# A change to a kernel

A Trainium2 kernel in raw Bass. Each change is traced through the code before it is run; then its result is given, and at the end why.

## The inputs

From the reference program:

~~~python
D_MODEL = 1024
BATCH = 1
SEQ = 256
DEPTH = 1
HEAD_DIM = 64
DIFF_HEADS = 4
DIFF_V_DIM = 2 * HEAD_DIM
DSA_HEADS = 4
DSA_LATENT = 128
DSA_V_DIM = 64
IDX_HEADS = 8
IDX_DIM = 32
DSA_TOPK_MAX = 256
MOBA_HEADS = 4
MOBA_BLOCK = 256
MOBA_TOPK_MAX = 3
N_BUCKETS = 32
MAX_DISTANCE = 128
N_BIAS_HEADS = DIFF_HEADS + DSA_HEADS + MOBA_HEADS
D_FF = 4 * D_MODEL
Q_BLOCK = 128
MOBA_Q_CHUNK = 32
EPS = 1e-6
A_Q = DIFF_HEADS * 2 * HEAD_DIM
A_K = DIFF_HEADS * 2 * HEAD_DIM
A_V = DIFF_HEADS * DIFF_V_DIM
B_Q = DSA_HEADS * DSA_LATENT
B_KV = DSA_LATENT
B_IQ = IDX_HEADS * IDX_DIM
B_IK = IDX_DIM
B_IW = IDX_HEADS
C_QKV = MOBA_HEADS * HEAD_DIM
G_COLS = 3 * D_MODEL
SPLIT_SIZES = (A_Q, A_K, A_V, B_Q, B_KV, B_IQ, B_IK, B_IW, C_QKV, C_QKV, C_QKV, G_COLS)
IN_COLS = A_Q + A_K + A_V + B_Q + B_KV + B_IQ + B_IK + B_IW + 3 * C_QKV + G_COLS
DEPTH_2 = 2
EXPAND = 2
D_MIX = EXPAND * D_MODEL
D_CONV = D_MIX // 2
D_RET = D_MIX - D_CONV
CONV_GROUPS = 8
CONV_K = 3
RET_HEADS = 8
def setup_inputs(seed=0):
    out = dict(first_inputs(seed))
    for name, value in second_inputs(seed + 1).items():
        if name != "x":
            out[name + "_2"] = value
    return out
def setup_inputs(seed=0):
    import zlib
    import numpy as np
    out = dict(_drawn_inputs(seed))
    spreads = {}
    factors = {'gate_b': 8.0, 'diff_subln': 3.589, 'dsa_kv_norm': 5.648}
    for name, (base, spread) in spreads.items():
        noise = np.random.default_rng([zlib.crc32(name.encode()), seed]).standard_normal(out[name].shape)
        drawn = base * np.exp(spread * noise) if base else spread * noise
        out[name] = __import__('jax').numpy.asarray(drawn.astype(out[name].dtype))
    for name, factor in factors.items():
        out[name] = (out[name] * factor).astype(out[name].dtype)
    return out
~~~

## The kernel

This version passes the check below. Parts that the changes do not touch are left out, as marked.

~~~python
import math
from contextlib import ExitStack
import numpy as np
import concourse.bass as bass
from concourse import mybir
F32 = mybir.dt.float32
F32R = mybir.dt.float32r
I32 = mybir.dt.int32
ALU = mybir.AluOpType
ACT = mybir.ActivationFunctionType
AX = mybir.AxisListType
P = 128
D = 1024
T = 256
KC = D // P
QT = T // P
HD = 64
# ... lines 18 to 24 left out
N_BUCKETS = 32
# ... lines 26 to 31 left out
U_WO = U_BR + 8
U_F1 = U_WO + 8
U_F2 = U_F1 + 32
# ... lines 35 to 37 left out
O_BR = U_BR
O_WO = O_BR + 24
O_F1 = O_WO + 8
O_F2 = O_F1 + 32
# ... lines 42 to 47 stand in the diff
C_C = 21
SCALE1, SHIFT1, GATE1, SHIFT2, SCALE2, GATE2 = range(6)
COLS = {}
_at = 0
for _name, _n in (("c", 8), ("ada_b", 48), ("norm_mix", 8), ("gate_b", 24), ("subln", 1), ("kv_norm", 1),
                  ("norm_mlp", 8), ("norm_final", 8), ("pre", 16), ("post", 16), ("conv", 48), ("freq", 2)):
# ... lines 54 to 56 left out
def lin(g, per, const):
    return const if g is None else g * per + const
# ... lines 59 to 74 left out
def _build(nc, ctx, xT, weights, ada, cols, dl, relb, onehot, ident_d, flip_d, cmask_d, decay, positions, w_uv, out):
    def tile_in(stack, name, shape, dt=F32):
        return stack.enter_context(nc.sbuf_tensor(name, shape, dt))
    def keep(name, shape, dt=F32):
        return tile_in(ctx, name, shape, dt)
    def sem(name):
        return ctx.enter_context(nc.semaphore(name))
    x = keep("x", [P, KC, T])
    u_hi = keep("u_hi", [P, KC, T], F32R)
    u_lo = keep("u_lo", [P, KC, T], F32R)
    raw = keep("raw", [P, RAW_PAIRS, 2 * KC * P])
    w_hi = keep("w_hi", [P, SLOTS, KC * P], F32R)
    w_lo = keep("w_lo", [P, SLOTS, KC * P], F32R)
# ... lines 88 to 214 left out
    o_out = p3("o_out", [P, KC, T])
    ph3.close()
    tab_d = nc.dram_tensor("tab_scratch", [12, 3 * P], F32, kind="Internal").ap()
    mm = [ctx.enter_context(nc.psum_tensor(f"mm{i}", [P, 512], F32)) for i in range(4)]
    ps_s = [ctx.enter_context(nc.psum_tensor(f"ps_s{i}", [P, 512], F32)) for i in range(2)]
    ps_t = ctx.enter_context(nc.psum_tensor("ps_t", [P, 512], F32))
    ps_o = ctx.enter_context(nc.psum_tensor("ps_o", [P, 512], F32))
    names = """ident_in tab_in dl_in pos_in start_pool pool_own raw_in0 raw_in1 raw_in2 raw_in3 small_in x_in tab_out bias_in flip_done bias_ready decay_in stored
        hi_ready lo_pool lo_dve unit_done part_done taken0 taken1 taken2 taken3
        ada_in0 ada_in1 ada_in2 ada_in3 mod_done mod_ready
        ones_ready act_own dve_own start_act start_dve tab_done tab_evac
        x_squared stat_done var_ready rstd_ready t_ready uhi_ready ulo_ready
        iw_tr iw_ready idx_done relu_ready idx_used kv_squared kv_stat kv_var kv_rstd kvT_ready kv_tr kv_tok_ready
        s_done s_taken max_ready exp_ready p_ready t_done pt_ready o_done o_taken vt_done vt_ready
# ... lines 229 to 238 stand in the diff
    ada_in = [S[f"ada_in{i}"] for i in range(4)]
    def col(name, i=0):
        return vec[:, COLS[name] + i:COLS[name] + i + 1]
    maps = []
# ... lines 243 to 250 left out
    norm_at = {c + 2: r for c, r in s_at.items()}
    t_at = {c + 3: r for c, r in s_at.items()}
    o_at = {c + 4: r for c, r in s_at.items()}
    SUB_AT = {17 + 3 * h: h for h in range(NH)}
# ... lines 255 to 262 stand in the diff
        if n < 8:
            return (ada_raw if n % 4 < 2 else ada_more)[:, n % 2, :], n % 4, n // 4 + 1
        return ada_raw[:, n % 2, :], n % 2, n // 2 - 1
    def ada_load(eng, n):
        dst, q, _ = ada_slot(n)
        if n >= 4:
            eng.wait_ge(S["ada_used"], 2 * n - (6 if n < 8 else 2))
        eng.dma_start(dst, ada[n]).then_inc(ada_in[q], 16)
    @block.sync
    def _(sp):
        sp.dma_start(vec[:, :], cols).then_inc(S["small_in"], 16)
        sp.dma_start(relb_s[:, :], relb).then_inc(S["tab_in"], 16)
        sp.dma_start(hot[:, :], onehot).then_inc(S["tab_in"], 16)
        sp.dma_start(dlb[:, :], bass.AP(dl.tensor, 0, [[0, P], [1, 4 * HD]])).then_inc(S["dl_in"], 16)
        sp.dma_start(pos_i[:, :], bass.AP(positions.tensor, 0, [[0, P], [1, T]])).then_inc(S["pos_in"], 16)
        def load(g, p):
            src = weights[p] if g is None else weights[bass.ds(g * 4 + p, 1)].rearrange("o p n -> p (o n)")
            if p >= RAW_PAIRS:
                n = 2 * p - 2 * RAW_PAIRS + 2
                sp.wait_ge(S["lo_pool"], lin(g, 8, n))
                if n % 4 == 0:
                    sp.wait_ge(S["lo_dve"], lin(g, 8, n))
            both = 2 * p + 1 < UNITS
            width = (2 if both else 1) * KC * P
            sp.dma_start(raw[:, p % RAW_PAIRS, 0:width], src[:, 0:width]).then_inc(raw_in[p % RAW_PAIRS], 16)
        sp.dma_start(ident[:, :], ident_d).then_inc(S["ident_in"], 16)
        for n in range(8):
            ada_load(sp, n)
            if n == 3:
                sp.dma_start(x[:, :, :], xT).then_inc(S["x_in"], 16)
        for p in range(4):
            load(None, p)
        n_loops = (UNITS // 2 - 4) // 4
        with sp.Fori(0, n_loops) as g:
            for i in range(4):
# ... lines 298 to 307 stand in the diff
            if c % 4 == 3:
                return
            pool.wait_ge(S["hi_ready"], lin(g, 8, c + 1))
            if c >= SLOTS:
                pool.wait_ge(S["unit_done"], lin(g, 8, c - SLOTS + 1))
            r = raw[:, (c // 2) % RAW_PAIRS, (c % 2) * KC * P:(c % 2 + 1) * KC * P]
            s = c % SLOTS
            nc.gpsimd.tensor_tensor(w_lo[:, s, :], r, w_hi[:, s, :].bitcast(F32), ALU.subtract)\
                .then_inc(S["lo_pool"], 2 if c % 4 == 2 else 1)
        own = Chain(pool, S["pool_own"])
        G = nc.gpsimd
        G.memset(ones[:, :], 1.0).then_inc(S["ones_ready"], 1)
        pool.wait_ge(S["dl_in"], 16)
        for e in range(2):
            G.tensor_tensor(dlp[:, e * HD:(e + 1) * HD], dlb[:, 2 * e * HD:(2 * e + 1) * HD],
# ... lines 323 to 325 left out
        own(G.tensor_copy(pos_f[:, :], pos_i[:, :]))
        for e in range(2):
            own(G.tensor_scalar(ang[:, e, :], pos_f[:, :], col("freq", e), None, ALU.mult))
        big = 12582912.0
        own(G.tensor_scalar(turns[:, :, :], ang[:, :, :], 1.0 / (2 * math.pi), big, ALU.mult, ALU.add))
        own(G.tensor_scalar(turns[:, :, :], turns[:, :, :], big, None, ALU.subtract))
        for cst in TWO_PI_PARTS:
            own(G.tensor_scalar(part_turn[:, :, :], turns[:, :, :], cst, None, ALU.mult))
            own(G.tensor_tensor(ang[:, :, :], ang[:, :, :], part_turn[:, :, :], ALU.subtract))
        G.tensor_scalar(ang[:, :, :], ang[:, :, :], PI_BELOW, -PI_BELOW, ALU.min, ALU.max)\
            .then_inc(S["start_pool"], 1)
        pool.wait_ge(S["start_act"], 4)
        own(G.tensor_tensor(cosT[:, :], cosT[:, :], cosT[:, :], ALU.mult))
        own(G.tensor_scalar(cosT[:, :], cosT[:, :], -2.0, 1.0, ALU.mult, ALU.add))
# ... lines 340 to 346 left out
                low(None, c)
        def u_lows(m):
            for k in range(1, KC, 2):
# ... lines 350 to 362 stand in the diff
            s = c % SLOTS
            per_c, per_o = turn
            pe.wait_ge(S["hi_ready"], lin(g, per_c, c + 1))
            pe.wait_ge(S["lo_dve" if c % 4 == 3 else "lo_pool"], lin(g, per_c, c + 1))
            per = KC // parts
            for q in range(parts):
                oo = o + q
                if first and oo >= 4:
                    pe.wait_ge(taken[oo % 4], lin(g, per_o, oo // 4))
                for k in range(per):
                    t = q * per + k
                    if ready is not None:
                        ready(k, t)
                    dst = mm[oo % 4][:, 0:T]
                    wh = w_hi[:, s, t * P:(t + 1) * P]
                    wl = w_lo[:, s, t * P:(t + 1) * P]
                    a, b = (first and k == 0), (last and k == per - 1)
                    nc.tensor.matmul(dst, wh, rhs_hi(k), start=a, stop=False)
# ... lines 381 to 386 stand in the diff
                pe.wait_ge(S[last[0]], last[1])
                last[:] = name, count
            return wait
# ... lines 390 to 395 left out
        def mod_columns(m, n):
            pe.wait_ge(S["ada_used"], KC * (n + 1))
            t_wait("mod_ready", n + 1)
            for j in range(KC):
                i = nc.tensor.matmul(ps_t[:, 496 + j:497 + j], ada_acc[:, j * P:(j + 1) * P], ones[:, 0:1],
                                     start=True, stop=True)
            i.then_inc(S["mod_done"], 1)
        def spread(n):
            pe.wait_ge(S["diag_ready"], DIAGS[n])
            o_wait(*SPREAD_USED[n])
            e = 1 if n == 2 else 0
            nc.tensor.matmul(ps_o[:, 0:T], ones[:, :], diag[:, 2 * e:2 * e + 2, :], start=True, stop=True)\
                .then_inc(S["rstd_ready"], 1)
            if n == 2:
                pe.wait_ge(S["diag_ready"], DIAGS[n] + 1)
                t_wait("x3_ready", KC)
                nc.tensor.matmul(ps_t[:, 0:T], ones[:, :], diag[:, 0:2, :], start=True, stop=True)\
                    .then_inc(S["r1_ready"], 1)
        mod_columns(0, 0)
        pe.wait_ge(S["x_squared"], 1)
        o_wait("var_ready", 1)
        for t in range(QT):
            for k in range(KC):
                i = nc.tensor.matmul(ps_o[:, t:t + 1], x_sq[:, k, t * P:(t + 1) * P], ones[:, 0:1],
# ... lines 420 to 423 left out
        def iw_transpose():
            pe.wait_ge(taken[C_IW % 4], 1)
# ... lines 426 to 437 left out
        def index_scores(n):
            t, hh = n // 4, n % 4
            if n == 0:
                for c in (C_IQ, C_IQ + 1, C_IK):
                    pe.wait_ge(taken[c % 4], c // 4 + 1)
# ... lines 443 to 462 left out
        def v_transpose(n):
            kind, h = vt_users[n]
            c = C_A + 3 * h + 2 if kind == "a" else C_C + 3 * h + 2
            pe.wait_ge(taken[c % 4], c // 4 + 1)
# ... lines 467 to 478 left out
        def scores(r):
            kind, h = heads[r]
            last_c = {"a": C_A + 3 * h + 1, "b": C_BQ + h, "c": C_C + 3 * (h // 2) + 1}[kind]
            for c in (last_c - 1, last_c):
                pe.wait_ge(taken[c % 4], c // 4 + 1)
# ... lines 484 to 500 left out
        def outputs(r):
# ... lines 502 to 505 left out
            if kind == "a":
                v, dst = v_tok[:, h, :, :], ps_o[:, 0:T]
            elif kind == "b":
                v, dst = kv_tok[:, :, :], ps_o[:, 0:T]
            else:
                e = h % 2
                v, dst = cv_tok[:, h // 2, :, e * HD:(e + 1) * HD], ps_o[e * HD:(e + 1) * HD, 0:T]
            nc.tensor.matmul(dst, v[:, 0, :], pt[:, 0:T], start=True, stop=False)
            nc.tensor.matmul(dst[:, P:T], v[:, 1, :], pt[:, T:T + P], start=False, stop=True)\
                .then_inc(S["o_done"], 1)
        def up_values(h):
            pe.wait_ge(S["o_taken"], NH + h + 1)
            t_wait("uv_taken", h + 1)
            dst = ps_t[HD * (h % 2):HD * (h % 2) + HD, 0:T]
            nc.tensor.matmul(dst, wuv[:, h, :], o_mid[:, :], start=True, stop=True).then_inc(S["uv_done"], 1)
        def subln_stat(h):
            pe.wait_ge(S["osq_ready"], h + 1)
            o_wait("ovar_ready", h + 1)
            nc.tensor.matmul(ps_o[:, 0:T], ones[:, :], o_var[:, h, :], start=True, stop=True)\
                .then_inc(S["ostat_done"], 1)
        def u_ready(m):
            def wait(k, t):
                if m < 2:
                    pe.wait_ge(S["ulo_ready"], KC * m + k + 1)
                elif k % 2:
                    pe.wait_ge(S["ulo_pool"], KC // 2 * (m - 2) + k // 2 + 1)
                else:
                    pe.wait_ge(S["ulo_ready"], KC * 2 + KC // 2 * (m - 2) + k // 2 + 1)
            return wait
# ... lines 535 to 541 stand in the diff
                bias_flip(FLIP_AT[c])
            if 4 <= c <= 11:
                index_scores(c - 4)
            if c == 5:
# ... lines 546 to 550 left out
            if c in MOD_AT:
                mod_columns(MOD_AT[c], MOD_AT[c])
# ... lines 553 to 563 left out
        for n, (kind, q) in enumerate(BR_UNITS):
# ... lines 565 to 572 left out
            unit(None, U_BR + n, o, lambda k: src_hi[:, k, :], lambda k: src_lo[:, k, :], parts=parts)
            o += parts
        for j in range(KC):
            unit(None, U_WO + j, O_WO + j, lambda k: m_hi[:, k, :], lambda k: m_lo[:, k, :],
                 ready=(lambda k, t: pe.wait_ge(S["ml_ready"], k + 1)) if j == 0 else None)
        def norm_stat(n, two=False):
            pe.wait_ge(S["sq_used"], SQ_ADDED[n] + KC - 1)
            pe.wait_ge(S["sq_ready"], SQ_BASE[n] + KC)
            o_wait("var_ready", n + 1)
            for e in range(2 if two else 1):
                for t in range(QT):
                    col_, tok = ps_o[:, 2 * e + t:2 * e + t + 1], slice(t * P, (t + 1) * P)
                    nc.tensor.matmul(col_, acc[:, e, tok], ones[:, 0:1], start=True, stop=False)
                    i = nc.tensor.matmul(col_, sq[:, 1, e, tok], ones[:, 0:1], start=False, stop=True)
# ... lines 587 to 598 stand in the diff
                for q in range(4):
                    unit(g, U_F2 + 4 * j + q, O_F2 + j, lambda k: h_hi[:, q * KC + k, :],
                         lambda k: h_lo[:, q * KC + k, :], first=q == 0, last=q == 3, turn=(16, 1))
        norm_stat(2, two=True)
        for l in range(LAYERS):
            uA = U_LAYER + LAYER_UNITS * l
            oA = O_LAYER + LAYER_OUTS * l
            def v_tr(g, o, H, h):
                pe.wait_ge(taken[o % 4], lin(g, 2, o // 4 + 1))
# ... lines 608 to 622 left out
            def ret_out(g, H, h):
# ... lines 624 to 631 left out
                    pe.wait_ge(S["ret_taken"], lin(g, 2, H + h))
                nc.tensor.matmul(ps_o[:, 0:T], vtr[:, h % 2, 0, :], sdec[:, h % 2, 0:T], start=True, stop=False)
                nc.tensor.matmul(ps_o[:, P:T], vtr[:, h % 2, 1, :], sdec[:, h % 2, T:T + P], start=False, stop=True)\
                    .then_inc(S["ro_done"], 1)
# ... lines 636 to 642 stand in the diff
                        head_stat(g, H // 2 - 1)
                    if i == 3:
                        ret_scores(g, H, 0)
                    if i == 4:
                        v_tr(g, o0 + 3, H, 1)
# ... lines 648 to 653 left out
            def head_stat(g, n):
# ... lines 655 to 657 left out
                elif g is None:
# ... lines 659 to 661 left out
                nc.tensor.matmul(ps_o[:, :], ones[:, :], src, start=True, stop=True).then_inc(S["rstat_done"], 1)
# ... lines 663 to 665 left out
            for i in range(8):
                unit(None, uA + 32 + i, oA + 32 + i, uh, ul)
                if i == 0:
                    head_stat(None, 4 * l + 3)
            with pe.Fori(0, 3) as g:
                for i in range(8):
                    unit(g, uA + 40 + i, oA + 40 + i, uh, ul)
# ... lines 673 to 682 left out
            if l + 1 < LAYERS:
                for j in range(KC):
# ... lines 685 to 688 left out
                    i.then_inc(S["sq_summed"], 1)
                spread(4)
    @block.scalar
    def _(act):
        own = Chain(act, S["act_own"])
        A = nc.scalar.activation
        def high(g, c):
# ... lines 696 to 698 left out
            if c >= SLOTS:
                act.wait_ge(S["unit_done"], lin(g, 8, c - SLOTS + 1))
            r = raw[:, (c // 2) % RAW_PAIRS, (c % 2) * KC * P:(c % 2 + 1) * KC * P]
            A(w_hi[:, c % SLOTS, :], r, ACT.Copy).then_inc(S["hi_ready"], 1)
        act.wait_ge(S["small_in"], 16)
        A(cond[:, :], vec[:, COLS["c"]:COLS["c"] + KC], ACT.Exp, scale=-1.0).then_inc(S["start_act"], 1)
        act.wait_ge(S["tab_done"], 1)
        A(tab_s[:, :], ps_t[0:12, 0:3 * P], ACT.Copy).then_inc(S["tab_evac"], 1)
# ... lines 707 to 712 left out
        def root(n):
            act.wait_ge(S["var_ready"], n + 1)
            w = 4 if n == 2 else 2
            A(tok_r[:, 0:w], tok_v[:, 0:w], ACT.Sqrt).then_inc(S["root_ready"], 1)
        def make_u_hi(m, shift):
            for k in range(KC):
                act.wait_ge(S["t_ready"], KC * m + k + 1)
                if shift is None:
                    A(u_hi[:, k, :], t_u[:, k % 2, :], ACT.Copy).then_inc(S["uhi_ready"], 1)
# ... lines 722 to 727 left out
        A(cosT[:, :], ang[:, 0, :], ACT.Sin, scale=0.5).then_inc(S["start_act"], 1)
# ... lines 729 to 739 left out
        def take(c, dst, w=P):
            A(dst, mm[c % 4][0:w, 0:T], ACT.Copy).then_inc(taken[c % 4], 1)
        def qkv_evac(c):
# ... lines 743 to 748 left out
            elif c == C_KV:
                take(c, kvf[:, :])
                act.wait_ge(taken[c % 4], c // 4 + 1)
# ... lines 752 to 777 left out
        def act_iw():
            act.wait_ge(S["iw_tr"], 1)
            A(iw[:, :, :], ps_t[:, 0:16], ACT.Copy).then_inc(S["iw_ready"], 1)
        def act_relu(n):
# ... lines 782 to 787 left out
            dst = relu_s[:, n % 2, :].rearrange("p (e k) -> p e k", e=2)[:, :, 0:nk]
            A(dst, src, ACT.Relu).then_inc(S["relu_ready"], 1)
        def act_kv_tok():
            act.wait_ge(S["kv_tr"], 1)
            A(kv_tok[:, :, :], ps_t[:, 0:T], ACT.Copy).then_inc(S["kv_tok_ready"], 1)
# ... lines 793 to 803 left out
        def act_pt(r):
# ... lines 805 to 807 left out
            A(probT[:, r % 2, :], ps_t[:, 0:3 * P], ACT.Copy).then_inc(S["pt_ready"], 1)
        def act_o(r):
            kind, h = heads[r]
            act.wait_ge(S["o_done"], r + 1)
            if kind == "a":
                A(o_raw[:, h, :], ps_o[:, 0:T], ACT.Copy).then_inc(S["o_taken"], 1)
                act.wait_ge(S["o_taken"], r + 1)
                A(o_var[:, h, :], o_raw[:, h, :], ACT.Square).then_inc(S["osq_ready"], 1)
            elif kind == "b":
                if h:
                    act.wait_ge(S["uv_done"], h)
                A(o_mid[:, :], ps_o[:, 0:T], ACT.Copy).then_inc(S["o_taken"], 1)
            else:
                e = h % 2
                A(oc_hi[e * HD:(e + 1) * HD, h // 2, :], ps_o[e * HD:(e + 1) * HD, 0:T], ACT.Copy)\
                    .then_inc(S["och_ready"], 1)
        def act_uv(h):
            e = h % 2
            act.wait_ge(S["uv_done"], h + 1)
            A(ob_hi[e * HD:(e + 1) * HD, h // 2, :], ps_t[e * HD:(e + 1) * HD, 0:T], ACT.Copy)\
                .then_inc(S["obh_ready"], 1)
        def act_gate(c):
            j = c - N_QKV
            A(gates[:, j, :], mm[c % 4][:, 0:T], ACT.Tanh, scale=0.5, bias=half_gb[:, j:j + 1])\
                .then_inc(taken[c % 4], 1)
        for c in range(N_QKV + N_GATE):
# ... lines 834 to 843 stand in the diff
                act_relu(c - 4)
            if c == 6:
                act.wait_ge(S["kv_var"], 1)
# ... lines 847 to 863 left out
            if OAH_AT <= c < OAH_AT + NH:
                h = c - OAH_AT
                act.wait_ge(S["ofin_ready"], h + 1)
                A(oa_hi[:, h, :], o_raw[:, h, :], ACT.Copy).then_inc(S["oah_ready"], 1)
# ... lines 868 to 873 stand in the diff
                    A(m_hi[:, j, :], merged[:, j, :], ACT.Copy, scale=0.5).then_inc(S["mh_ready"], 1)
        def square_x(n, j, src, scale=None):
            if n == 4 and j >= 2:
                act.wait_ge(S["sq_summed"], j - 1)
            elif n == 5 and j < 2:
                act.wait_ge(S["sq_summed"], KC - 1 + j)
            elif j != 1 and SQ_ADDED[n] + j:
                act.wait_ge(S["sq_used"], SQ_ADDED[n] + max(j - 1, 0))
            elif n > 1:
                act.wait_ge(S["stat_done"], n)
            if scale is None:
                A(sq[:, j % 2, 0, :], src, ACT.Square).then_inc(S["sq_ready"], 1)
            else:
                own(A(sq[:, j % 2, 0, :], src, ACT.Square))
                A(sq[:, j % 2, 1, :], src, ACT.Square, scale=scale).then_inc(S["sq_ready"], 1)
        for j in range(KC):
# ... lines 890 to 895 stand in the diff
        make_u_hi(1, SHIFT2)
        def up_turn(g, base):
            for i in range(8):
                c, o, f = U_F1 + base + i, O_F1 + base + i, base + i
                act.wait_ge(S["unit_done"], lin(g, 8, c + 1))
                if f >= 2:
                    act.wait_ge(S["hl_ready"], lin(g, 8, f - 1))
                A(relu_h[:, f % 2, :], mm[o % 4][:, 0:T], ACT.Relu).then_inc(taken[o % 4], 1)
                high(g, c + SLOTS)
# ... lines 905 to 914 stand in the diff
        act.wait_ge(S["mod_ready"], 6)
        act.dma_start(dec[:, :, :], decay).then_inc(S["decay_in"], 16)
        for j in range(KC):
            for q in range(4):
                c = U_F2 + 4 * j + q
                act.wait_ge(S["unit_done"], c + 1)
                high(None, c + SLOTS)
            o = O_F2 + j
            act.wait_ge(taken[o % 4], o // 4 + 1)
            square_x(2, j, x[:, j, :], scale=col("norm_final", j))
        root(2)
        make_u_hi(2, None)
        for l in range(LAYERS):
            uA = U_LAYER + LAYER_UNITS * l
            oA = O_LAYER + LAYER_OUTS * l
            H = RH * l
            def a_turn(g, n0):
                c0, o0, hb = uA + 8 * n0, oA + 8 * n0, H + 2 * n0
                def step(i):
                    act.wait_ge(S["unit_done"], lin(g, 8, c0 + i + 1))
                def v_copy(i, h):
                    if hb + h >= 2:
                        act.wait_ge(S["rv_tr"], lin(g, 2, hb + h - 1))
                    A(vfr[:, h, :], mm[(o0 + i) % 4][:, 0:T], ACT.Copy).then_inc(taken[(o0 + i) % 4], 1)
                def vt_copy(h):
# ... lines 940 to 942 left out
                    A(vtr[:, h, :, :], ps_t[:, 0:T], ACT.Copy).then_inc(S["rv_ready"], 1)
                def z_tanh(i, h):
                    act.wait_ge(taken[(o0 + i) % 4], lin(g, 2, (o0 + i) // 4 - 1))
                    A(th[:, h, :], mm[(o0 + i) % 4][:, 0:T], ACT.Tanh, scale=0.5).then_inc(S["th_ready"], 1)
                def o_copy(h):
                    act.wait_ge(S["ro_done"], lin(g, 2, hb + h + 1))
                    n = 2 * n0 + h
                    dst = ret[:, n, :] if g is None else ret[:, bass.ds(g * 2 + n, 1), :][:, 0, :]
                    ds2 = ret_sq[:, n, :] if g is None else ret_sq[:, bass.ds(g * 2 + n, 1), :][:, 0, :]
                    A(dst, ps_o[:, 0:T], ACT.Copy).then_inc(S["ret_taken"], 1)
                    act.wait_ge(S["ret_taken"], lin(g, 2, hb + h + 1))
                    A(ds2, dst, ACT.Square).then_inc(S["retsq_ready"], 1)
# ... lines 955 to 968 left out
            def conv_high(g, n):
                act.wait_ge(S["yc_ready"], lin(g, 2, 8 * l + n + 1))
                dst = mix_hi[:, n, :] if g is None else mix_hi[:, bass.ds(g * 2 + n, 1), :][:, 0, :]
                A(dst, cy[:, n % 2, :], ACT.Copy, scale=0.5).then_inc(S["ych_ready"], 1)
            def b_turn(g, n0):
                c0, o0 = uA + 32 + 8 * n0, oA + 32 + 8 * n0
                for e in range(2):
                    n = 2 * n0 + e
                    for i in range(4):
                        ii = 4 * e + i
                        o = o0 + ii
                        act.wait_ge(S["unit_done"], lin(g, 8, c0 + ii + 1))
                        if i == 0:
                            act.wait_ge(taken[(o + 1) % 4], lin(g, 2, (o + 1) // 4 - 1))
                            A(cc[:, e, :], mm[o % 4][:, 0:T], ACT.Copy).then_inc(taken[o % 4], 1)
                        if i == 3:
                            act.wait_ge(taken[o % 4], lin(g, 2, o // 4 - 1))
                            A(th_c[:, e, :], mm[o % 4][:, 0:T], ACT.Tanh, scale=0.5).then_inc(S["th_ready"], 1)
                        high(g, c0 + ii + SLOTS)
                        if i == 0 and n:
                            conv_high(g, n - 1)
                        if ii == 1 and n0 == 0:
                            act.wait_ge(S["rvar_ready"], 4 * l + 4)
                            A(ret_sq[:, :, :], ret_sq[:, :, :], ACT.Sqrt).then_inc(S["rrstd_ready"], 1)
                        if i == 2:
                            act.wait_ge(S["yr_ready"], lin(g, 2, 8 * l + n + 1))
                            dst = mix_hi[:, KC + n, :] if g is None else mix_hi[:, bass.ds(g * 2 + KC + n, 1), :][:, 0, :]
                            A(dst, qr[:, e, :], ACT.Copy, scale=0.5).then_inc(S["yrh_ready"], 1)
# ... lines 997 to 1000 left out
            for j in range(KC):
                for q in range(2):
                    c = uA + 64 + 2 * j + q
# ... lines 1004 to 1017 stand in the diff
    @block.vector
    def _(dve):
        own = Chain(dve, S["dve_own"])
        V = nc.vector
        def low(g, c):
            if c % 4 != 3 or c >= UNITS:
                return
            dve.wait_ge(S["hi_ready"], lin(g, 8, c + 1))
            if c >= SLOTS:
                dve.wait_ge(S["unit_done"], lin(g, 8, c - SLOTS + 1))
            r = raw[:, (c // 2) % RAW_PAIRS, (c % 2) * KC * P:(c % 2 + 1) * KC * P]
            s = c % SLOTS
            V.tensor_tensor(w_lo[:, s, :], r, w_hi[:, s, :].bitcast(F32), ALU.subtract).then_inc(S["lo_dve"], 4)
        dve.wait_ge(S["start_act"], 1)
        own(V.tensor_scalar(cond[:, :], cond[:, :], 1.0, None, ALU.add))
        own(V.reciprocal(cond[:, :], cond[:, :]))
        own(V.tensor_tensor(cond[:, :], cond[:, :], vec[:, COLS["c"]:COLS["c"] + KC], ALU.mult))
        def ada_step(a):
            part_, k = a // KC, a % KC
            n = a // 2
            slot, q, seen = ada_slot(n)
            dve.wait_ge(ada_in[q], 16 * seen)
            src = slot[:, (a % 2) * D:(a % 2 + 1) * D]
            if k == 0:
                if part_:
                    dve.wait_ge(S["mod_done"], part_)
                ins = V.tensor_scalar(ada_acc[:, :], src, cond[:, k:k + 1], None, ALU.mult)
            else:
                ins = V.scalar_tensor_tensor(ada_acc[:, :], src, cond[:, k:k + 1], ada_acc[:, :], ALU.mult, ALU.add)
            ins.then_inc(S["ada_used"], 1)
            dve.wait_ge(S["ada_used"], a + 1)
        def mod_take(m):
            dve.wait_ge(S["mod_done"], m + 1)
            V.tensor_tensor(mod[:, m, :], ps_t[:, 496:504], vec[:, COLS["ada_b"] + KC * m:COLS["ada_b"] + KC * (m + 1)],
                            ALU.add).then_inc(S["mod_ready"], 1)
        def variance(n):
            if n == 4:
                dve.wait_ge(S["sq_summed"], KC)
# ... lines 1056 to 1068 left out
            dve.wait_ge(S["root_ready"], n + 1)
            for e in ((1, 0) if n == 2 else (0,)):
# ... lines 1071 to 1073 left out
                ins.then_inc(S["diag_ready"], 1)
        def make_u(m, scale, shift):
            r = ps_o[:, 0:T]
            def lo(k):
# ... lines 1078 to 1081 left out
                if shift is None:
                    V.tensor_tensor(u_lo[:, k, :], t_u[:, k % 2, :], hi, ALU.subtract).then_inc(S["ulo_ready"], 1)
                else:
                    V.scalar_tensor_tensor(u_lo[:, k, :], t_u[:, k % 2, :], mod[:, shift, k:k + 1], hi,
                                           ALU.add, ALU.subtract).then_inc(S["ulo_ready"], 1)
            def slot_read(k):
# ... lines 1088 to 1092 left out
                elif KC // 2 * (m - 2) + k // 2:
                    dve.wait_ge(S["ulo_pool"], KC // 2 * (m - 2) + k // 2)
            for k in range(KC):
                slot_read(k)
                V.scalar_tensor_tensor(t_u[:, k % 2, :], x[:, k, :], scale(k), r, ALU.mult, ALU.mult)\
                    .then_inc(S["t_ready"], 1)
# ... lines 1099 to 1128 left out
        def idx_add(n):
# ... lines 1130 to 1135 left out
            dst = score_tile(t)
# ... lines 1137 to 1145 left out
        def topk_round(t):
            dst = score_tile(t)
# ... lines 1148 to 1176 left out
        def normalise(r):
# ... lines 1178 to 1193 left out
            V.scalar_tensor_tensor(p[:, T:T + P], p0[:, T:T + P], rsum[:, ms[0], 1:2], p[:, T:T + P],
                                   ALU.mult, ALU.add).then_inc(S["p_ready"], 1)
# ... lines 1196 to 1199 left out
        def c_low(h):
            e = h % 2
            s = slice(e * HD, (e + 1) * HD)
            dve.wait_ge(S["och_ready"], h + 1)
            V.tensor_tensor(oc_lo[s, h // 2, :], ps_o[s, 0:T], oc_hi[s, h // 2, :].bitcast(F32), ALU.subtract)\
# ... lines 1205 to 1211 left out
        for c in range(N_QKV + N_GATE):
            dve.wait_ge(S["unit_done"], c + 1)
# ... lines 1214 to 1231 left out
            if c in o_at and heads[o_at[c]][0] == "c":
                c_low(heads[o_at[c]][1])
            if c in UV_AT:
                b_low(UV_AT[c])
# ... lines 1236 to 1243 stand in the diff
                h = c - FIN_AT
                dve.wait_ge(S["orstd_ready"], 1)
                V.scalar_tensor_tensor(o_raw[:, h, :], o_raw[:, h, :], subln[:, 0:1], o_var[:, h, :], ALU.mult, ALU.mult)\
                    .then_inc(S["ofin_ready"], 1)
# ... lines 1248 to 1253 left out
        own(V.scalar_tensor_tensor(a_mix[:, 1, :], mod[:, SCALE2, :], 1.0, vec[:, COLS["norm_mlp"]:COLS["norm_mlp"] + KC],
                                   ALU.add, ALU.mult))
        o = O_BR
        parts_seen = 0
        for n, (kind, q) in enumerate(BR_UNITS):
            parts = 2 if kind == "a" else 4
            for e in range(parts):
# ... lines 1261 to 1264 left out
                else:
                    dve.wait_ge(S["unit_done"], U_BR + n + 1)
                g_ = gates[:, {"a": 0, "b": KC, "c": 2 * KC}[kind] + j, :]
                if kind == "a":
                    V.scalar_tensor_tensor(merged[:, j, :], g_, 1.0, mm[o % 4][:, 0:T], ALU.add, ALU.mult)\
                        .then_inc(taken[o % 4], 1)
                else:
                    V.scalar_tensor_tensor(part[:, o % 2, :], g_, 1.0, mm[o % 4][:, 0:T], ALU.add, ALU.mult)\
                        .then_inc(taken[o % 4], 1)
                    dve.wait_ge(taken[o % 4], o // 4 + 1)
                    ins = V.tensor_tensor(merged[:, j, :], merged[:, j, :], part[:, o % 2, :], ALU.add)
# ... lines 1276 to 1280 left out
            low(None, U_BR + n + SLOTS)
# ... lines 1282 to 1286 left out
        def add_square(n, j, two=False):
# ... lines 1288 to 1291 left out
            else:
                ins = V.tensor_tensor(acc[:, 0:w, :], acc[:, 0:w, :], sq[:, j % 2, 0:w, :], ALU.add)
            ins.then_inc(S["sq_used"], 1)
            dve.wait_ge(S["sq_used"], SQ_ADDED[n] + j + 1)
        for j in range(KC):
            o = O_WO + j
            dve.wait_ge(S["unit_done"], U_WO + j + 1)
            V.scalar_tensor_tensor(x[:, j, :], mm[o % 4][:, 0:T], mod[:, GATE1, j:j + 1], x[:, j, :], ALU.mult, ALU.add)\
                .then_inc(taken[o % 4], 1)
# ... lines 1301 to 1309 stand in the diff
                dve.wait_ge(taken[o % 4], lin(g, 2, o // 4 + 1))
                own(V.tensor_tensor(h_full[:, f % 2, :], relu_h[:, f % 2, :], relu_h[:, f % 2, :], ALU.mult))
                dve.wait_ge(S["hh_ready"], lin(g, 8, f + 1))
                sl = (lambda t: t[:, f, :]) if g is None else (lambda t: t[:, bass.ds(g * 8 + f, 1), :][:, 0, :])
# ... lines 1314 to 1327 stand in the diff
                c = U_F2 + 4 * j + q
                dve.wait_ge(S["unit_done"], c + 1)
                if q == 3:
                    o = O_F2 + j
                    V.scalar_tensor_tensor(x[:, j, :], mm[o % 4][:, 0:T], mod[:, GATE2, j:j + 1], x[:, j, :],
                                           ALU.mult, ALU.add).then_inc(taken[o % 4], 1)
                low(None, c + SLOTS)
# ... lines 1335 to 1341 left out
        dve.wait_ge(S["r1_ready"], 1)
        for k in range(KC):
            V.scalar_tensor_tensor(x[:, k, :], x[:, k, :], col("norm_final", k), ps_t[:, 0:T], ALU.mult, ALU.mult)\
                .then_inc(S["x3_ready"], 1)
        own(V.memset(cv[:, :, 0:2], 0.0))
        for l in range(LAYERS):
            uA = U_LAYER + LAYER_UNITS * l
            oA = O_LAYER + LAYER_OUTS * l
            H = RH * l
            def a_turn(g, n0):
                c0, o0, hb = uA + 8 * n0, oA + 8 * n0, H + 2 * n0
                def rotate(i, h, is_k):
                    ps, dst = mm[(o0 + i) % 4], (kr if is_k else qr)[:, h, :]
# ... lines 1355 to 1358 left out
                    V.tensor_tensor(rt2[HD:P, :], ps[0:HD, 0:T], sinT[0:HD, :], ALU.mult)\
                        .then_inc(taken[(o0 + i) % 4], 1)
                    dve.wait_ge(taken[(o0 + i) % 4], lin(g, 2, (o0 + i) // 4 + 1))
                    V.tensor_tensor(dst, rt1[:, :], rt2[:, :], ALU.add).then_inc(S["rot_ready"], 1)
# ... lines 1363 to 1371 left out
                def silu_z(i, h):
                    n = 2 * n0 + h
                    dst = zsil[:, n, :] if g is None else zsil[:, bass.ds(g * 2 + n, 1), :][:, 0, :]
                    dve.wait_ge(S["th_ready"], lin(g, 2, ZU[l] + 2 * n0 + h + 1))
                    V.scalar_tensor_tensor(dst, th[:, h, :], 1.0, mm[(o0 + i) % 4][:, 0:T], ALU.add, ALU.mult)\
                        .then_inc(taken[(o0 + i) % 4], 1)
                    dve.wait_ge(taken[(o0 + i) % 4], lin(g, 2, (o0 + i) // 4 + 1))
                for i in range(8):
                    dve.wait_ge(S["unit_done"], lin(g, 8, c0 + i + 1))
# ... lines 1381 to 1391 left out
            def head_var(g, n):
                dve.wait_ge(S["rstat_done"], lin(g, 1, n + 1))
                q = 2 * (n % 4)
                dst = ret_sq[:, q:q + 2, :] if g is None else ret_sq[:, bass.ds(g * 2 + q, 2), :]
                own(V.tensor_scalar(rv[:, :, :], ps_o[:, :].rearrange("p (a t) -> p a t", a=2), 1.0 / P, EPS, ALU.mult, ALU.add))
                V.reciprocal(dst, rv[:, :, :]).then_inc(S["rvar_ready"], 1)
# ... lines 1398 to 1411 left out
            def b_turn(g, n0):
                c0, o0 = uA + 32 + 8 * n0, oA + 32 + 8 * n0
                def row(t, n):
                    return t[:, n, :] if g is None else t[:, bass.ds(g * 2 + n, 1), :][:, 0, :]
                for e in range(2):
# ... lines 1417 to 1420 left out
                    for i in range(4):
# ... lines 1422 to 1425 left out
                        dve.wait_ge(S["unit_done"], lin(g, 8, c0 + ii + 1))
                        if i == 1:
                            dve.wait_ge(taken[(o - 1) % 4], lin(g, 2, (o - 1) // 4 + 1))
# ... lines 1429 to 1437 left out
                        if i == 3:
                            dve.wait_ge(S["th_ready"], lin(g, 2, ZU[l] + 8 + n + 1))
                            V.scalar_tensor_tensor(rt2[:, :], th_c[:, e, :], 1.0, ps, ALU.add, ALU.mult).then_inc(tk, 1)
# ... lines 1441 to 1443 left out
                        low(g, c0 + ii + SLOTS)
                        if ii == 0 and n0 == 0:
# ... lines 1446 to 1466 left out
            for j in range(KC):
                for q in range(2):
                    c = uA + 64 + 2 * j + q
                    dve.wait_ge(S["unit_done"], c + 1)
                    low(None, c + SLOTS)
                if j:
                    add_square(n_out, j - 1)
# ... lines 1474 to 1485 stand in the diff
                make_u(3 + l, lambda k: col("pre", KC * (l + 1) + k), None)
BR_UNITS = [("a", 0), ("a", 1), ("b", 0), ("a", 2), ("c", 0), ("a", 3), ("b", 1), ("c", 1)]
# ... lines 1488 to 1495 stand in the diff
for _bits in (8, 11, 24):
    _q = 2.0 ** (math.floor(math.log2(_rest)) + 1 - _bits)
    TWO_PI_PARTS.append(math.floor(_rest / _q) * _q)
# ... lines 1499 to 1538 left out
def _constants():
# ... lines 1540 to 1542 left out
    half = N_BUCKETS // 2
# ... lines 1544 to 1589 left out
~~~

## The check

Each version is built for the chip and then run in the instruction-level simulator with its race detector on. The run must end, and the outputs must be finite and agree with the reference within bounds. A version can fail by a data race, a semaphore race, a deadlock, NaN or inf, wrong values, a read of memory that it has not written, or a refusal by the build. The simulator fills memory that was never written with NaN and refuses most reads of bytes that still belong to an earlier tile.

## Change 1, to the kernel above

~~~diff
--- before.py
+++ after.py
@@ -42,6 +42,7 @@
 O_LAYER = O_F2 + 8
 LAYER_OUTS = 72
 SLOTS = 4
+FIRST = 3
 RAW_PAIRS = 4
 C_IW, C_IQ, C_IK, C_KV, C_BQ = 0, 1, 3, 4, 5
 C_A = 9
@@ -229,10 +230,10 @@
         uv_done uv_taken osq_ready ostat_done ovar_ready orstd_ready ofin_ready oah_ready oal_ready
         obh_ready
         m_ready mh_ready ml_ready sq_ready
-        hh_ready hl_ready x_final
+        hh_ready hl_ready
         rot_ready rv_tr rv_ready rs_done rs_taken ro_done ret_taken retsq_ready th_ready
         rstat_done rvar_ready rrstd_ready yr_ready yrh_ready mixr_ready yc_ready ych_ready mixc_ready
-        start_in ada_used och_ready sq_used root_ready diag_ready r1_ready x3_ready sq_summed ulo_pool x_new""".split()
+        start_in ada_used och_ready sq_used root_ready diag_ready r1_ready x3_ready sq_summed ulo_pool y_ready x_pool x_new""".split()
     S = {n: sem(n) for n in names}
     raw_in = [S[f"raw_in{i}"] for i in range(RAW_PAIRS)]
     taken = [S[f"taken{i}"] for i in range(4)]
@@ -255,8 +256,8 @@
     UV_AT = {29 + 3 * h: h for h in range(NH)}
     VT_AT = {13 + 3 * h: 1 + h for h in range(NH)} | {25: 5, 28: 6}
     FLIP_AT = {2: 0, 3: 1, 4: 2, 6: 3, 7: 4, 8: 5}
-    ADA_AT = 26
-    MOD_AT = {ADA_AT + KC * (m - 1): m for m in (2, 3, 4)}
+    ADA_AT = 2
+    MOD_AT = {ADA_AT + 2 * KC * (m - 1) - 1: m for m in (2, 3, 4)}
     ROOT_AT, FIN_AT, OAH_AT, OAL_AT = 30, 31, 35, 37
     block = ctx.enter_context(nc.Block())
     def ada_slot(n):
@@ -298,10 +299,11 @@
                 load(g, 4 + i)
         for p in range(4 + 4 * n_loops, (UNITS + 1) // 2):
             load(None, p)
-        for half in range(2):
-            sp.wait_ge(S["x_final"], 4 * half + 4)
-            sp.dma_start(out[:, 4 * half:4 * half + 4, :], x[:, 4 * half:4 * half + 4, :]).then_inc(S["stored"], 16)
-        sp.wait_ge(S["stored"], 32)
+        for q in range(4):
+            sp.wait_ge(S["x_new"], KC // 2 + q + 1)
+            sp.wait_ge(S["x_pool"], KC // 2 + q + 1)
+            sp.dma_start(out[:, 2 * q:2 * q + 2, :], x[:, 2 * q:2 * q + 2, :]).then_inc(S["stored"], 16)
+        sp.wait_ge(S["stored"], 64)
     @block.gpsimd
     def _(pool):
         def low(g, c):
@@ -350,13 +352,20 @@
                 pool.wait_ge(S["uhi_ready"], KC * m + k + 1)
                 G.tensor_tensor(u_lo[:, k, :], t_u[:, k % 2, :], u_hi[:, k, :].bitcast(F32), ALU.subtract)\
                     .then_inc(S["ulo_pool"], 1)
+        def x_adds(l):
+            pool.wait_ge(S["x3_ready"], KC)
+            for j in range(1, KC, 2):
+                pool.wait_ge(S["y_ready"], KC * l + j + 1)
+                G.tensor_tensor(x[:, j, :], x[:, j, :], o_out[:, j, :], ALU.add).then_inc(S["x_pool"], 1)
         for c in range(SLOTS):
             low(None, c)
         lows(SLOTS, U_LAYER + SLOTS)
         u_lows(2)
         lows(U_LAYER + SLOTS, U_LAYER + LAYER_UNITS + SLOTS)
+        x_adds(0)
         u_lows(3)
         lows(U_LAYER + LAYER_UNITS + SLOTS, UNITS)
+        x_adds(1)
     @block.tensor
     def _(pe):
         def unit(g, c, o, rhs_hi, rhs_lo, ready=None, parts=1, first=True, last=True, turn=(8, 2)):
@@ -381,6 +390,22 @@
                     nc.tensor.matmul(dst, wh, rhs_lo(k), start=False, stop=False)
                     i = nc.tensor.matmul(dst, wl, rhs_hi(k), start=False, stop=b)
                 i.then_inc(S["unit_done"] if q == parts - 1 else S["part_done"], 1)
+        def first_units(c, o, ready):
+            for q in range(FIRST):
+                pe.wait_ge(S["hi_ready"], c + q + 1)
+                pe.wait_ge(S["lo_dve" if (c + q) % 4 == 3 else "lo_pool"], c + q + 1)
+                if o + q >= 4:
+                    pe.wait_ge(taken[(o + q) % 4], (o + q) // 4)
+            for k in range(KC):
+                ready(k, k)
+                for q in range(FIRST):
+                    dst, s = mm[(o + q) % 4][:, 0:T], (c + q) % SLOTS
+                    wh, wl = w_hi[:, s, k * P:(k + 1) * P], w_lo[:, s, k * P:(k + 1) * P]
+                    nc.tensor.matmul(dst, wh, u_hi[:, k, :], start=k == 0, stop=False)
+                    nc.tensor.matmul(dst, wh, u_lo[:, k, :], start=False, stop=False)
+                    i = nc.tensor.matmul(dst, wl, u_hi[:, k, :], start=False, stop=k == KC - 1)
+                    if k == KC - 1:
+                        i.then_inc(S["unit_done"], 1)
         def one_at_a_time(first, value):
             last = [first, value]
             def wait(name, count):
@@ -535,7 +560,10 @@
         uh = lambda k: u_hi[:, k, :]
         ul = lambda k: u_lo[:, k, :]
         for c in range(N_QKV + N_GATE):
-            unit(None, c, c, uh, ul, ready=u_ready(0) if c == 0 else None)
+            if c == 0:
+                first_units(c, c, u_ready(0))
+            elif c >= FIRST:
+                unit(None, c, c, uh, ul)
             if c == 1:
                 iw_transpose()
             if c in FLIP_AT:
@@ -587,12 +615,13 @@
             i.then_inc(S["stat_done"], 1)
             spread(n)
         norm_stat(1)
-        for i in range(8):
-            unit(None, U_F1 + i, O_F1 + i, uh, ul, ready=u_ready(1) if i == 0 else None)
+        first_units(U_F1, O_F1, u_ready(1))
+        mod_columns(GATE2, GATE2)
+        for i in range(FIRST, 8):
+            unit(None, U_F1 + i, O_F1 + i, uh, ul)
         with pe.Fori(0, 3) as g:
             for i in range(8):
                 unit(g, U_F1 + 8 + i, O_F1 + 8 + i, uh, ul)
-        mod_columns(5, 5)
         pe.wait_ge(S["hl_ready"], 32)
         with pe.Fori(0, 2) as g:
             for j in range(4):
@@ -636,7 +665,10 @@
             def turn(g, n0):
                 c0, o0, H = uA + 8 * n0, oA + 8 * n0, RH * l + 2 * n0
                 for i in range(8):
-                    unit(g, c0 + i, o0 + i, uh, ul, ready=u_ready(2 + l) if n0 + i == 0 else None)
+                    if n0 + i == 0:
+                        first_units(c0, o0, u_ready(2 + l))
+                    elif n0 or i >= FIRST:
+                        unit(g, c0 + i, o0 + i, uh, ul)
                     if i == 1:
                         v_tr(g, o0, H, 0)
                     if i == 2 and n0:
@@ -834,10 +866,8 @@
             act.wait_ge(S["unit_done"], c + 1)
             (qkv_evac if c < N_QKV else act_gate)(c)
             high(None, c + SLOTS)
-            if c % 2 == 0 and 10 <= (c - 8) // 2 < 20:
-                ada_load(act, (c - 8) // 2)
-            if c == 1:
-                act_iw()
+            if c % 4 == 1 and 10 <= (c + 35) // 4 < 20:
+                ada_load(act, (c + 35) // 4)
             if c in FLIP_AT:
                 act_bias(FLIP_AT[c])
             if 4 <= c <= 11:
@@ -868,6 +898,8 @@
         for n, (kind, q) in enumerate(BR_UNITS):
             act.wait_ge(S["unit_done"], U_BR + n + 1)
             high(None, U_BR + n + SLOTS)
+            if n < 2:
+                ada_load(act, 20 + n)
             if kind == "c":
                 for j in range(4 * q, 4 * q + 4):
                     act.wait_ge(S["m_ready"], j + 1)
@@ -890,6 +922,8 @@
             o = O_WO + j
             act.wait_ge(S["unit_done"], U_WO + j + 1)
             high(None, U_WO + j + SLOTS)
+            if j in (2, 4):
+                ada_load(act, 21 + j // 2)
             act.wait_ge(taken[o % 4], o // 4 + 1)
             square_x(1, j, x[:, j, :])
         root(1)
@@ -905,10 +939,6 @@
                 act.wait_ge(taken[o % 4], lin(g, 2, o // 4 + 1))
                 dst = h_hi[:, f, :] if g is None else h_hi[:, bass.ds(g * 8 + f, 1), :][:, 0, :]
                 A(dst, relu_h[:, f % 2, :], ACT.Square).then_inc(S["hh_ready"], 1)
-                if g is None and i in (2, 4):
-                    ada_load(act, 21 + i // 2)
-        ada_load(act, 20)
-        ada_load(act, 21)
         up_turn(None, 0)
         with act.Fori(0, 3) as g:
             up_turn(g, 8)
@@ -1004,14 +1034,14 @@
                     act.wait_ge(S["unit_done"], c + 1)
                     if q == 1:
                         o = oA + 64 + j
-                        A(o_out[:, j, :], mm[o % 4][:, 0:T], ACT.Copy).then_inc(taken[o % 4], 1)
+                        square_x(3 + 2 * l, j, mm[o % 4][:, 0:T])
+                        A(o_out[:, j, :], mm[o % 4][:, 0:T], ACT.Identity, scale=col("post", KC * l + j))\
+                            .then_inc(taken[o % 4], 1)
                     high(None, c + SLOTS)
-                act.wait_ge(taken[o % 4], o // 4 + 1)
-                square_x(3 + 2 * l, j, o_out[:, j, :])
             root(3 + 2 * l)
             if l + 1 < LAYERS:
                 for j in range(KC):
-                    act.wait_ge(S["x_new"], KC * l + j + 1)
+                    act.wait_ge(S["x_pool" if j % 2 else "x_new"], j // 2 + 1)
                     square_x(4 + 2 * l, j, x[:, j, :])
                 root(4 + 2 * l)
                 make_u_hi(3 + l, None)
@@ -1236,8 +1266,8 @@
             if c in SUB_AT:
                 sub_var(SUB_AT[c])
             low(None, c + SLOTS)
-            if 0 <= c - ADA_AT < 3 * KC:
-                ada_step(2 * KC + c - ADA_AT)
+            if c % 2 == 0 and 0 <= (c - ADA_AT) // 2 < 3 * KC:
+                ada_step(2 * KC + (c - ADA_AT) // 2)
             if c in MOD_AT:
                 mod_take(MOD_AT[c])
             if FIN_AT <= c < FIN_AT + NH:
@@ -1301,9 +1331,13 @@
             low(None, U_WO + j + SLOTS)
             if j:
                 add_square(1, j - 1)
+            if j < KC - 1:
+                ada_step(5 * KC + j)
         variance(1)
         dve.wait_ge(S["rstd_ready"], 2)
         make_u(1, lambda k: a_mix[:, 1, k:k + 1], SHIFT2)
+        ada_step(6 * KC - 1)
+        mod_take(GATE2)
         def up_turn(g, base):
             for i in range(8):
                 c, o, f = U_F1 + base + i, O_F1 + base + i, base + i
@@ -1314,14 +1348,11 @@
                 V.tensor_tensor(sl(h_lo), h_full[:, f % 2, :], sl(h_hi).bitcast(F32), ALU.subtract)\
                     .then_inc(S["hl_ready"], 1)
                 low(g, c + SLOTS)
-                if g is None:
-                    ada_step(5 * KC + i)
         up_turn(None, 0)
         with dve.Fori(0, 3) as g:
             own.enter(g, 8)
             up_turn(g, 8)
             own.leave(3)
-        mod_take(5)
         dve.wait_ge(S["mod_ready"], 6)
         for j in range(KC):
             for q in range(4):
@@ -1474,12 +1505,14 @@
             variance(n_out)
             dve.wait_ge(S["rstd_ready"], n_out + 1)
             last = l + 1 == LAYERS
-            dve.wait_ge(S["x3_ready"], KC)
+            dve.wait_ge(taken[(oA + 71) % 4], (oA + 71) // 4 + 1)
             for j in range(KC):
-                own(V.scalar_tensor_tensor(o_out[:, j, :], o_out[:, j, :], col("post", KC * l + j), ps_o[:, 0:T],
-                                           ALU.mult, ALU.mult))
-                V.tensor_tensor(x[:, j, :], x[:, j, :], o_out[:, j, :], ALU.add)\
-                    .then_inc(S["x_final" if last else "x_new"], 1)
+                V.tensor_tensor(o_out[:, j, :], o_out[:, j, :], ps_o[:, 0:T], ALU.mult).then_inc(S["y_ready"], 1)
+                if j % 2 == 0:
+                    dve.wait_ge(S["y_ready"], KC * l + j + 1)
+                    V.tensor_tensor(x[:, j, :], x[:, j, :], o_out[:, j, :], ALU.add).then_inc(S["x_new"], 1)
+            dve.wait_ge(S["x_new"], KC // 2 * (l + 1))
+            dve.wait_ge(S["x_pool"], KC // 2 * (l + 1))
             if not last:
                 variance(n_out + 1)
                 dve.wait_ge(S["rstd_ready"], n_out + 2)
@@ -1488,8 +1521,8 @@
 SQ_BASE = {1: 0, 2: KC, 3: 2 * KC, 4: 3 * KC, 5: 4 * KC}
 SQ_ADDED = {1: 0, 2: KC - 1, 3: 2 * (KC - 1), 4: 3 * (KC - 1), 5: 3 * (KC - 1)}
 DIAGS = {0: 1, 1: 2, 2: 3, 3: 5, 4: 6, 5: 7}
-SPREAD_USED = {0: ("t_ready", KC), 1: ("t_ready", 2 * KC), 2: ("t_ready", 3 * KC), 3: ("x_new", KC),
-               4: ("t_ready", 4 * KC), 5: ("x_final", KC)}
+SPREAD_USED = {0: ("t_ready", KC), 1: ("t_ready", 2 * KC), 2: ("t_ready", 3 * KC), 3: ("y_ready", KC),
+               4: ("t_ready", 4 * KC), 5: ("y_ready", 2 * KC)}
 ZU = [0, 16]
 TWO_PI_PARTS = []
 _rest = 2 * math.pi
~~~

### Trace

1. Hunks in order.
 - `FIRST = 3` is added.
 - Semaphore `x_final` goes; `y_ready` and `x_pool` come, a net gain of one.
 - `ADA_AT` 26 becomes 2, and `MOD_AT` is spread to two units per step.
 - The SP store is four chunks of `x`, gated on `x_new` and `x_pool`.
 - Pool gains `x_adds`, touching odd rows of `x` and `o_out`.
 - PE gains `first_units` on banks `mm`, used for unit 0, for `U_F1` and for each layer. `mod_columns(GATE2, GATE2)` moves before the rest of F1.
 - ACT main loop: `ada_load` has a new schedule, and the two lines `if c == 1:` / `act_iw()` are deleted.
 - ACT BR and WO loops take loads 20 to 23.
 - ACT layer end: square and scaled Identity straight from `mm`; waits on `x_pool`/`x_new`.
 - DVE: `ada_step` schedule, steps 40 to 46 in WO, 47 and `mod_take` after `make_u(1)`.
 - DVE layer tail: `y_ready`, even-row adds. `SPREAD_USED` names `y_ready`.

2. Semaphore count and names. Is `x_final` used anywhere still printed? SP, DVE and `SPREAD_USED` all drop it. One extra semaphore is added against the 256 on the core, of which some are reserved. The list holds on the order of 120 names, so this closes.

3. `first_units(0, 0, u_ready(0))`. Units 0, 1 and 2 go to banks mm0, mm1 and mm2 and slots 0, 1 and 2. It waits `hi_ready` 1, 2, 3 and `lo_pool` 1, 2, 3. Pool adds 1, 1, then 2 for c = 0, 1, 2, so `lo_pool` reaches 4 and the wait for 3 is met. Does interleaving groups break accumulation? Each group has its own bank, and the PSUM page limits the clear of a `start` matmul to one bank. `unit_done` gets three increments on the last k in order 0, 1, 2, as the unit numbering needs. Units 1 and 2 are skipped by `elif c >= FIRST`. It closes.

4. `first_units(U_F1, O_F1, ...)`. `O_F1 = O_BR + 32`, and the wait `taken[(o + q) % 4] >= (o + q) // 4` is the count that `unit` uses with g None. The loop resumes at `range(FIRST, 8)`. In a layer, `turn(None, 0)` runs units 0 to 2 at i = 0, and i = 1, 2 are skipped only when n0 is 0. It closes.

5. Deferred modulation steps. DVE runs `ada_step(16 + (c - 2) // 2)` on even c from 2 to 48, so a = 16 at c = 2, 27 at c = 24 and 39 at c = 48. Part 2 ends at a = 23, c = 16; `MOD_AT` maps 17, 33 and 49 to 2, 3 and 4. PE at c = 17 waits `ada_used` 24, met after c = 16. At c = 18, a = 24 waits `mod_done` 3, given by `mod_columns(2, 2)`. Whether `mod_take` sits behind a DVE wait on later PE work at c = 17 depends on left out lines.

6. Loads. ACT at c = 5 loads n = 10 with wait `2 * 10 - 2 = 18`; 16 prologue steps plus those at c = 2 and 4 give 18. At c = 41, n = 19 waits 36; steps through c = 40 give 36. Loads 20 and 21 wait 38 and 40, and 40 is reached at c = 48. Load 22 at WO j = 2 waits 42, after j = 1; load 23 at j = 4 waits 44, after j = 3. The counts close, provided DVE gets through its loop.

7. The deleted `act_iw()`. What did it do? `act.wait_ge(S["iw_tr"], 1)`, then `A(iw[:, :, :], ps_t[:, 0:16], ACT.Copy).then_inc(S["iw_ready"], 1)`. It is the printed writer of `iw` and the printed increment of `iw_ready`. The diff has no added call of it. Is the transposition gone too? No: PE keeps `if c == 1: iw_transpose()`, and the index heads still run with `index_scores(c - 4)` and `act_relu(c - 4)`. So `iw` is still a required input and its evacuation from `ps_t` is now missing. Could another call stand in left out ACT lines? The removed call stood in the loop as the c == 1 case; a second call would be a redundant evacuation, and nothing printed suggests one.

8. Who waits on `iw_ready`? Candidate one is PE. `one_at_a_time` has `pe.wait_ge(S[last[0]], last[1])` and then records the `(name, count)` that releases the bank. `iw_transpose` writes `ps_t`, whose release is ACT's copy, the increment of `iw_ready`. If it records `("iw_ready", 1)`, the next `ps_t` user waits `iw_ready >= 1` against a value that stays 0. The body of `iw_transpose` is left out beyond its first wait, so that registration is inferred from the pattern of `mod_columns`, which does `t_wait("mod_ready", n + 1)`.

9. Candidate two is DVE. `idx_add(n)` consumes the index weights; its body is left out, but data written by ACT and read by another engine needs a semaphore, and the only printed one that the copy into `iw` itself raises is `iw_ready`. Even if PE passed, DVE would stop there. If neither waited, `iw` would be read unwritten. The semaphore exists for a wait, so the hang comes first.

10. How far does the hang spread? If PE stops at c = 2, unit 3 is never issued, and `unit_done` stops at 3. ACT at each later unit waits `unit_done`, DVE does the same, Pool's later `low` waits on `unit_done`, and SP waits on `lo_pool`. No engine can raise `iw_ready`. This is on every schedule.

11. Remaining places, briefly. `x_adds(0)` follows `lows` up to `U_LAYER + LAYER_UNITS + SLOTS`, whose `unit_done` needs end at layer 0's last unit, so Pool reaches it. `y_ready` is 8l + j + 1 and the waits match. SP chunk q waits 4 + q + 1 on both semaphores, covering rows 2q and 2q + 1. ACT's `square_x(4, ...)` waits `j // 2 + 1` on the right semaphore. DVE waits the last `taken` before reading `o_out`; ACT is strict FIFO by the Trainium skill's ScalarE queue remark. None of these fails earlier.

12. Weighing: the new schedules check out by count, but the deleted `act_iw()` leaves `iw_ready` with no printed increment while its producer and consumers remain. The forecast is a hang around unit 2, or at the latest in the index additions; an unseen second call is the only printed escape.

Verdict before the run: it deadlocks (chance of passing: 4 in 100).

### Result

The version deadlocked.

~~~text
DeadlockException: Deadlock detected!
simulate(): machine quiescent with 23 timeline(s) still parked — deadlock:
  The program has branches, so an instruction said to be still to come may never run.
  Core 0: DVE is stuck at I-8612 (TensorScalarPtr, kernel.py:1170): iw_ready (Sem148) is 0 and must be >= 1. Nothing found on this core adds to it.
  Core 0: PE is stuck at I-702 (Matmult
~~~

## Trying a fix

Step 7 found the fault: the deleted `act_iw()`. The message confirms it: DVE, as in step 9, needs `iw_ready` (Sem148) at 1, finds 0, and nothing adds to it. The PE entry is cut. The ACT call must return at `c == 1`.

~~~diff
--- before.py
+++ after.py
@@ -869,4 +869,6 @@
             if c % 4 == 1 and 10 <= (c + 35) // 4 < 20:
                 ada_load(act, (c + 35) // 4)
+            if c == 1:
+                act_iw()
             if c in FLIP_AT:
                 act_bias(FLIP_AT[c])
~~~

At c == 1 ACT waits `iw_tr`; PE supplies it after `taken` of unit 0, which ACT gave at c == 0, so no cycle arises. The copy then raises `iw_ready` to 1. The load at c == 5 still finds `ada_used` 18. The remaining risk is a second fault that the hang hid: a race in the odd and even row adds, the new modulation schedule or the interleaved first units. Their printed counts close, so a pass is likely. Chance of passing: 88 in 100.

The patched version passed the check.

The run confirms that the restored call ends the deadlock, and the check passes; the patched version was not run on a chip. The patch cures the fault: the copy into `iw` and its increment return. It gives up no part of the change, and the new load schedule, `x_adds` and `first_units` stay. They passed together and were not tested one by one.

## Why change 1 failed

The rule comes from the code and the message: a wait needs an increment that still executes. Before the change, the call at `c == 1` in the ACT loop supplied the increment of `iw_ready` that DVE waits for. A chip would hang too, since a semaphore that no instruction raises never reaches 1; the Trainium skill's page on debugging hangs lists unsatisfiable semaphore waits as a cause.

The trace in hindsight. Step 7 decided it, and the message settles its doubt about a second call: none adds to the semaphore.

Step 10 says that ACT at each later unit waits `unit_done` and adds "DVE does the same". That is not where DVE stops: it is parked on `iw_ready` instead; the message as printed does not reach ACT. Step 10's "unit 3 is never issued" is false: DVE is parked in `idx_add`, which its loop calls only from c = 5 on, behind its wait for `unit_done` 6. The PE wait in step 8 rests on the left-out body of `iw_transpose`; the printed message does not reach PE's semaphore, so it stays open. Step 9 guessed the consumer in the left-out body of `idx_add`; DVE's wait is confirmed, and the message's line 1170, less the 30 lines by which the hunk headers there shift, is line 1140 of the first version, which lies in that body.

The counts of steps 3 to 6 recount correctly, and the patched version keeps those schedules.

To carry over. When an edit reschedules calls in one engine's loop, list every neighbouring call that the diff deletes, and check that each semaphore it incremented still has an increment for the waits that remain on other engines.
